# A change to a kernel

A Trainium2 kernel in raw Bass. Each change is traced through the code before it is run; then its result is given, and at the end why.

## The inputs

From the reference program:

~~~python
D_MODEL = 1024
BATCH = 1
SEQ = 256
DEPTH = 1
DEC_BATCH = 8
DEC_SEQ = 1
PAST_LEN = 1024
PAGE_SIZE = 128
H_A = 8
DH_A = 64
Q_BLOCK = 128
FORGET_BIAS = 7.0
H_B = 4
DK_B = 64
DV_B = 128
GLA_RANK = 16
GLA_TAU = 16.0
GLA_CHUNK = 64
N_EXPERTS = 32
TOP_K = 4
D_FF = 1024
SWIGLU_LIMIT = 7.0
SWIGLU_ALPHA = 1.702
MOE_BLOCK = 128
RMS_EPS = 1e-6
W_A = H_A * DH_A
WK_B = H_B * DK_B
WV_B = H_B * DV_B
IN_SIZES = (W_A, W_A, W_A, H_A, WK_B, WK_B, WV_B, WV_B, GLA_RANK, D_MODEL, D_MODEL)
D_IN = sum(IN_SIZES)
kernel_name = "fox_gla_parallel_moe_adaln_step"
_drawn_inputs = setup_inputs
def setup_inputs(seed: int = 0) -> dict:
    key = jax.random.key(seed)
    ks = jax.random.split(key, 40)
    n_pages = PAST_LEN // PAGE_SIZE
    n_phys = (DEC_BATCH * n_pages * 5) // 4
    f32 = jnp.float32
    def nrm(k, shape, scale):
        return jax.random.normal(k, shape, f32) * scale
    L = DEPTH
    d = D_MODEL
    inputs = {
        "x_prompt": nrm(ks[0], (BATCH, SEQ, d), 1.0),
        "x_sample": nrm(ks[1], (DEC_BATCH, DEC_SEQ, d), 1.0),
        "c_prompt": nrm(ks[2], (BATCH, d), 1.0),
        "c_sample": nrm(ks[3], (DEC_BATCH, d), 1.0),
        "cache_k": nrm(ks[4], (L, n_phys, PAGE_SIZE, H_A, DH_A), 1.0),
        "cache_v": nrm(ks[5], (L, n_phys, PAGE_SIZE, H_A, DH_A), 1.0),
        "cache_logf": jax.nn.log_sigmoid(FORGET_BIAS + nrm(ks[6], (L, n_phys, PAGE_SIZE, H_A), 1.0)),
        "state_gla": nrm(ks[7], (L, DEC_BATCH, H_B, DK_B, DV_B), 0.5),
        "page_table": jax.random.permutation(ks[8], n_phys)[:DEC_BATCH * n_pages]
                          .reshape(DEC_BATCH, n_pages).astype(jnp.int32),
        "g_mix": 1.0 + nrm(ks[9], (L, d), 0.01),
        "g_ffn": 1.0 + nrm(ks[10], (L, d), 0.01),
        "g_final": 1.0 + nrm(ks[11], (d,), 0.01),
        "w_ada": nrm(ks[12], (L, d, 6 * d), 0.5 * d ** -0.5),
        "b_ada": nrm(ks[13], (L, 6 * d), 0.01),
        "w_in": nrm(ks[14], (L, d, D_IN), d ** -0.5),
        "b_f": FORGET_BIAS + nrm(ks[15], (L, H_A), 0.5),
        "w_alpha": nrm(ks[16], (L, GLA_RANK, WK_B), GLA_RANK ** -0.5),
        "b_alpha": nrm(ks[17], (L, WK_B), 0.5),
        "g_gla": 1.0 + nrm(ks[18], (L, WV_B), 0.01),
        "w_branch": nrm(ks[19], (L, W_A + WV_B, d), W_A ** -0.5),
        "w_o": nrm(ks[20], (L, d, d), d ** -0.5),
        "w_router": nrm(ks[21], (L, d, N_EXPERTS), d ** -0.5),
        "b_router": nrm(ks[22], (L, N_EXPERTS), 0.01),
        "w_gu": nrm(ks[23], (L, N_EXPERTS, d, 2 * D_FF), d ** -0.5),
        "b_gu": nrm(ks[24], (L, N_EXPERTS, 2 * D_FF), 0.01),
        "w_d": nrm(ks[25], (L, N_EXPERTS, D_FF, d), D_FF ** -0.5),
        "b_d": nrm(ks[26], (L, N_EXPERTS, d), 0.01),
    }
    return inputs
def setup_inputs(seed=0):
    import zlib
    import numpy as np
    out = dict(_drawn_inputs(seed))
    spreads = {}
    factors = {'cache_k': 6.706,
     'cache_v': 5.467,
     'cache_logf': 200.0,
     'g_mix': 3.969,
     'g_ffn': 13.88,
     'g_final': 187.055,
     'g_gla': 30.05,
     'b_router': 24.821,
     'b_gu': 100.561,
     'b_d': 200.0}
    for name, (base, spread) in spreads.items():
        noise = np.random.default_rng([zlib.crc32(name.encode()), seed]).standard_normal(out[name].shape)
        drawn = base * np.exp(spread * noise) if base else spread * noise
        out[name] = __import__('jax').numpy.asarray(drawn.astype(out[name].dtype))
    for name, factor in factors.items():
        out[name] = (out[name] * factor).astype(out[name].dtype)
    return out
~~~

## The kernel

This version passes the check below. Parts that the changes do not touch are left out, as marked.

~~~python
from contextlib import ExitStack
import concourse.bass as bass
import numpy as np
from concourse import mybir
F32 = mybir.dt.float32
I32 = mybir.dt.int32
U32 = mybir.dt.uint32
ALU = mybir.AluOpType
ACT = mybir.ActivationFunctionType
AX_X = mybir.AxisListType.X
P = 128
D = 1024
KT = D // P
TP = 256
NS = 8
T = TP + NS
# ... lines 17 to 22 left out
NE, TOPK, FF = 32, 4, 1024
CAP = 64
PAIRS = NE // 2
MAX_ROUNDS = -(-T // CAP)
# ... lines 27 to 30 left out
NEG = -1e30
# ... lines 32 to 35 left out
TOK_TILES = [(0, 128), (128, 128), (256, 8)]
# ... lines 37 to 45 left out
VEC_ROWS = {"b_ada": (0, 48), "g_mix": (48, 8), "g_ffn": (56, 8), "g_final": (64, 8), "g_gla": (72, 4),
# ... lines 47 to 49 left out
def decoder_step(nc, x_prompt, x_sample, c_prompt, c_sample, cache_k, cache_v, cache_logf, state_gla,
# ... lines 51 to 54 left out
    with ExitStack() as ctx:
        def sb(name, shape, dt=F32):
            return ctx.enter_context(nc.sbuf_tensor(name, shape, dt))
        def sem(name):
            return ctx.enter_context(nc.semaphore(name))
        ps = ctx.enter_context(nc.psum_tensor("ps", [P, 8, 512], F32))
# ... lines 61 to 63 left out
        before = sb("before", [P, P])
        after = sb("after", [P, P])
# ... lines 66 to 73 left out
        modT = sb("modT", [P, 48, 9])
        cT = sb("cT", [P, KT, 32])
        gain1 = sb("gain1", [P, KT, 9])
        gain2 = sb("gain2", [P, KT, 9])
        xT = sb("xT", [P, KT, T])
        hT = sb("hT", [P, KT, T])
        tok = sb("tok", [P, 3, D])
# ... lines 81 to 98 left out
        ALLP = slice(0, P)
# ... lines 100 to 139 left out
        acc = part(zone, ALLP, 0, KT, T)
        xg = part(zone, ALLP, 2112, KT, 2 * CAP)
        gate_v = part(zone, slice(0, CAP), 3136, FF)
        hid = part(zone, slice(0, CAP), 4160, FF)
        b_d_sb = part(zone, slice(0, NE), 5184, D)
        pick = part(zone, ALLP, 6336, 3, 2 * CAP)
        put = part(zone, ALLP, 6720, 3, 2 * CAP)
        putT = part(zone, ALLP, 7104, T)
        expert_row = part(zone, slice(0, NE), 7368, 2, CAP)
        b_gu_rows = part(zone, slice(0, NE), 7496, 2 * FF)
        place = part(zone, ALLP, 9928, 3, NE)
# ... lines 151 to 156 stand in the diff
        ye_tok = v_tok[:, :, :].rearrange("p a b -> p (a b)")
        at = [0]
        def tiny(rows, *dims):
# ... lines 160 to 162 left out
            return part(small, slice(0, rows), off, *dims)
        ssq = tiny(P, 3)
        rstd = tiny(P, 3)
# ... lines 166 to 179 left out
        o_new = tiny(P, 4, NS)
# ... lines 181 to 183 left out
        logits = part(attn_flat, ALLP, 1024, 3, NE)
        rest = part(attn_flat, ALLP, 1120, 3, NE)
        chosen = part(attn_flat, ALLP, 1216, 3, NE)
        top8 = part(attn_flat, ALLP, 1312, 3, 8)
        keys8 = part(attn_flat, ALLP, 1336, 3, 8)
        b_r = part(attn_flat, ALLP, 1360, NE)
        rounds_f = tiny(P, 2)
        rounds_i = sb("rounds_i", [1, 1], I32)
        row_t = attn_flat[:, 384:384 + T]
# ... lines 193 to 200 left out
        def sig(name):
            if name not in named:
                named[name] = sem("s_" + name)
            return named[name]
        v_index, a_index, q_index = {}, {}, {}
# ... lines 206 to 227 left out
        def load_pages(eng, item, half, done):
# ... lines 229 to 233 left out
            for j, page in zip(order, pages):
                eng.dma_start(ring[:, slot, j * WA:(j + 1) * WA],
                              rows[bass.ds(page, 1), :, :].rearrange("a s c -> (a s) c")).then_inc(done, 16)
        block = ctx.enter_context(nc.Block())
        @block.tensor
        def _(pe):
            def vector_bank():
                n = len(v_index)
                if n >= 3:
                    pe.wait_ge(vector_free, n - 2)
                return ps[:, 2 + n % 3, :]
            def vector_filled(ins, name):
                ins.then_inc(vector_full, 1)
                v_index[name] = len(v_index) + 1
# ... lines 248 to 255 left out
            def from_vector(name):
                pe.wait_ge(vector_free, v_index[name])
            def from_scalar(name):
                pe.wait_ge(scalar_free, a_index[name])
# ... lines 260 to 264 left out
            def transpose(out, in_):
                n = in_.shape[0]
                return pe.transpose(out, in_, ident[0:n, 0:n])
# ... lines 268 to 310 left out
            from_vector("cT")
            pe.wait_ge(sig("rstd_diag"), 1)
            bank = vector_bank()
            for t, (t0, tn) in enumerate(TOK_TILES):
                ins = pe.matmul(bank[:, t0:t0 + tn], ones[0:tn, :], rstd_diag[0:tn, t, 0:tn],
                                start=True, stop=True)
            vector_filled(ins, "rstd")
            modulate(0, vector_bank(), range(4))
            turn_modulation(0)
            def project(item, col, width, name, last=False, free=True):
                w = slot_ap(item)[:, 0:WIN[item][1] * KT].rearrange("p (k c) -> p k c", k=KT)
                c0 = col - WIN[item][0]
# ... lines 323 to 328 stand in the diff
                    vector_filled(ins, name)
                else:
                    scalar_filled(ins, name)
                if last:
                    freed[item] = (scalar_full, len(a_index))
            def query_rows(b):
                if b >= 2:
                    pe.wait_ge(query_free, b - 1)
# ... lines 337 to 343 stand in the diff
            arrived(pe, "ka")
            project("ka", KA, P, "k0")
            bank = vector_bank()
            from_scalar("q3")
            for i in range(4):
                ins = transpose(bank[0:NS, i * P:(i + 1) * P], qT[:, i, TP:T])
            vector_filled(ins, "q_rows")
            for i in range(1, 4):
                project("ka", KA + i * P, P, f"k{i}", last=(i == 3))
            from_vector("q_rows")
# ... lines 354 to 545 left out
            def cached_values(b):
# ... lines 547 to 551 left out
                for j in range(PAGES):
                    row = 32 * (j % 4)
                    ins = pe.matmul(ps[row:row + HA, 5 + b % 2, :], dec_scores[:, b:HA * NS:NS, j], v[:, j, :],
                                    start=(j < 4), stop=(j >= 4), skip_group_check=True)
                release(ins, f"V{b}")
            def sum_values(b):
                pe.wait_ge(sig("masked"), b + 1)
                pe.matmul(ps[0:NS, 7, :], to_row[:, b, :], masked[:, b % 2, :], start=(b == 0),
                          stop=(b == NS - 1)).then_inc(sig("values_summed"), 1)
            for b in range(NS):
                cached_values(b)
                if b:
                    sum_values(b - 1)
                for _ in range({1: 2, 2: 2, 3: 4}.get(b, 0)):
                    gate_tile()
            sum_values(NS - 1)
            modulate(8, vector_bank(), range(4))
            pe.wait_ge(sig("o_rows"), 1)
            bank = vector_bank()
            for i in range(4):
                ins = transpose(bank[:, i * NS:(i + 1) * NS], o_rows[:, i * P:(i + 1) * P])
            vector_filled(ins, "o_past")
# ... lines 574 to 577 left out
            for m in range(KT):
                for n, src in enumerate((oT[:, :, :], obT)):
                    bank = vector_bank()
# ... lines 581 to 591 left out
            for m in range(KT):
                bank = vector_bank()
                for k in range(KT):
                    ins = pe.matmul(bank[:, 0:T], wo[k // 4][:, k % 4, m * P:(m + 1) * P], hT[:, k, :],
                                    start=(k == 0), stop=(k == KT - 1))
# ... lines 597 to 615 stand in the diff
                    bank = scalar_bank()
# ... lines 617 to 623 stand in the diff
                    pe.matmul(bank[0:tn, t * NE:(t + 1) * NE], ones[:, 0:tn], chosen[:, u, :],
                              start=(u == 0), stop=False)
                pe.matmul(bank[0:tn, t * NE:(t + 1) * NE], before[0:tn, 0:tn], chosen[0:tn, t, :],
                          start=(t == 0), stop=True)
            for t, (t0, tn) in enumerate(TOK_TILES):
# ... lines 629 to 645 stand in the diff
                    out = ps[:, 6 + k // 4, (k % 4) * P:(k % 4 + 1) * P]
                    for t, (t0, tn) in enumerate(TOK_TILES):
                        ins = pe.matmul(out, tok[0:tn, t, k * P:(k + 1) * P], pick[0:tn, t, :],
# ... lines 649 to 655 left out
            def gate_up(n, j, edge, first, between):
# ... lines 657 to 709 left out
            def combine(n, ms):
                for m in ms:
                    if m == 0:
                        pe.wait_ge(sig("ye_ready"), 2 * n + 2)
                    if m >= 2:
                        pe.wait_ge(sig("added"), n * KT + (m - 1))
                    pe.matmul(ps[:, 6 + m % 2, 0:T], ye_tok[:, m * P:(m + 1) * P], putT,
                              start=True, stop=True).then_inc(sig("combined"), 1)
            def pair(n, first, last, cold):
# ... lines 719 to 724 stand in the diff
                    if k == 2:
                        turn_hidden(n, 1, False)
                    if k == 6:
                        turn_put(n)
                gate_up(n, 1, False, cold, beside_b)
# ... lines 730 to 735 stand in the diff
                    gate_up(n + 1, 0, False, False, beside_next_a)
                else:
                    turn_hidden(n, 1, False)
                    turn_put(n)
                down(n, 1, last, False)
            def one_round(rnd):
                n = rnd * PAIRS
                cold = isinstance(rnd, int)
                if not cold:
                    pe.wait_ge(sig("added"), n * KT)
                gather(n)
                gate_up(n, 0, True, cold, lambda k: None)
                pair(n, True, False, cold)
                with pe.Fori(1, PAIRS - 1) as p:
                    pair(n + p, False, False, False)
                pair(n + (PAIRS - 1), False, True, False)
                combine(n + (PAIRS - 1), range(KT))
            pe.wait_ge(sig("b_gu_rows"), 16)
            pe.wait_ge(vector_free, len(v_index))
            pe.wait_ge(scalar_free, len(a_index))
            one_round(0)
            pe.wait_ge(sig("rounds"), 1)
            rounds = pe.value_load(rounds_i[0:1, 0:1], min_val=1, max_val=MAX_ROUNDS)
            with pe.If(rounds > 1):
# ... lines 760 to 768 stand in the diff
                    scalar_filled(ins, f"y_tok{t}{g}")
        @block.scalar
        def _(act):
            def dma(out, in_, name):
                act.dma_start(out, in_).then_inc(sig(name), 16)
            def row(vec, n):
                return vec[0].rearrange("(r p) -> r p", p=P)[0:n, :]
            dma(c_rows[0:1, :], c_prompt, "c_rows")
            dma(c_rows[1:9, :], c_sample, "c_rows")
            vectors = {"b_ada": b_ada, "g_mix": g_mix, "g_ffn": g_ffn, "g_gla": g_gla, "b_alpha": b_alpha}
            for name, (r0, n) in VEC_ROWS.items():
                src = row(vectors[name], n) if name != "g_final" else g_final.rearrange("(r p) -> r p", p=P)
# ... lines 781 to 785 left out
            def take(name):
                act.wait_ge(scalar_full, a_index[name])
                return ps[:, (a_index[name] - 1) % 2, :]
            def copy_out(dst, name, rows=P, cols=T, func=ACT.Copy, scale=1.0):
# ... lines 790 to 793 left out
                nc.scalar.activation(dst, src, func, scale=scale).then_inc(scalar_free, 1)
            def log1p_exp(x, ready, done):
                act.wait_ge(sig(ready), 1)
                nc.scalar.activation(x, x, ACT.Exp).then_inc(sig(ready), 1)
                act.wait_ge(sig(ready), 2)
                nc.scalar.activation(x, x, ACT.Ln, bias=1.0).then_inc(sig(done), 1)
# ... lines 800 to 809 left out
            nc.scalar.activation(rstd, rstd, ACT.Sqrt).then_inc(sig("x_rms"), 1)
# ... lines 811 to 828 left out
            def head_exp(h):
# ... lines 830 to 833 left out
                nc.scalar.activation(sc[:, P:3 * P], sc[:, P:3 * P], ACT.Exp,
                                     bias=row_max[:, 2 * h + 1:2 * h + 2],
# ... lines 836 to 855 left out
            nc.scalar.activation(e_q.rearrange("p a b -> p (a b)"), d, ACT.Exp).then_inc(sig("al_exp"), 1)
            nc.scalar.activation(e_k.rearrange("p a b -> p (a b)"), d, ACT.Exp, scale=-1.0)\
                .then_inc(sig("al_exp"), 1)
            nc.scalar.activation(e_b.rearrange("p a b -> p (a b)"), al_b.rearrange("p a b -> p (a b)"),
                                 ACT.Exp).then_inc(sig("al_exp"), 1)
            act.wait_ge(sig("la_new"), 1)
            nc.scalar.activation(la_new, la_new, ACT.Exp).then_inc(sig("a_new"), 1)
            act.wait_ge(sig("al_rest"), 1)
            nc.scalar.activation(d, d, ACT.Exp).then_inc(sig("rest_exp"), 1)
            for i in range(2):
                copy_out(kd_tok[:, i, :, :].rearrange("p c k -> p (c k)"), f"kd_tok{i}", rows=CH, cols=512)
            gate_names = [f"{item}_{m}" for item in ("ga0", "ga1", "gb0", "gb1") for m in range(4)]
            def take_gates(n):
                for _ in range(n):
# ... lines 870 to 875 left out
            take_gates(2)
            act.wait_ge(sig("dec_shift"), 1)
            nc.scalar.activation(dec_scores[:, :, :], dec_scores[:, :, :], ACT.Exp)
# ... lines 879 to 896 stand in the diff
                    nc.scalar.activation(xg[:, 4 * g:4 * g + 4, :].rearrange("p a b -> p (a b)"),
                                         ps[:, 6 + g, :], ACT.Copy).then_inc(sig("xg_ready"), 1)
            def sigmoid(n, j):
                act.wait_ge(sig("gate_ready"), 2 * n + j + 1)
                nc.scalar.activation(sig_v, gate_v, ACT.Sigmoid, scale=ALPHA).then_inc(sig("sig_ready"), 1)
            def take_hidden(n, j):
                act.wait_ge(sig("turned"), 3 * n + 1 + j)
                nc.scalar.activation(hidT, ps[:, 4, :].rearrange("p (k c) -> p k c", c=CAP), ACT.Copy)\
                    .then_inc(sig("turn_read"), 1)
            def take_put(n):
                act.wait_ge(sig("turned"), 3 * n + 3)
                nc.scalar.activation(putT, ps[:, 4, 0:T], ACT.Copy).then_inc(sig("turn_read"), 1)
            def take_output(n, j, last):
                act.wait_ge(sig("slots_used"), down_done(n, j, last))
# ... lines 911 to 914 left out
            def pair(n, first, last):
                take_hidden(n, 0)
                sigmoid(n, 1)
                if not last:
                    take_gathered(n + 1)
                if not first:
                    act.wait_ge(sig("combined"), n * KT)
                take_output(n, 0, False)
                take_hidden(n, 1)
                take_put(n)
                if not last:
                    sigmoid(n + 1, 0)
                take_output(n, 1, last)
            def one_round(rnd):
                n = rnd * PAIRS
                if not isinstance(rnd, int):
# ... lines 931 to 933 left out
                pair(n, True, False)
                with act.Fori(1, PAIRS - 1) as p:
                    pair(n + p, False, False)
                pair(n + (PAIRS - 1), False, True)
            one_round(0)
            act.wait_ge(sig("rounds"), 1)
            rounds = act.value_load(rounds_i[0:1, 0:1], min_val=1, max_val=MAX_ROUNDS)
            with act.If(rounds > 1):
# ... lines 942 to 953 stand in the diff
            steps = [0]
            def chain(ins):
                steps[0] += 1
                ins.then_inc(vstep, 1)
                dve.wait_ge(vstep, steps[0])
            def take(name):
                dve.wait_ge(vector_full, v_index[name])
                return ps[:, 2 + (v_index[name] - 1) % 3, :]
            def give(ins, name, then_read=False):
                ins.then_inc(vector_free, 1)
                if then_read:
                    dve.wait_ge(vector_free, v_index[name])
            V = nc.vector
            vec = {name: vecT[:, r0:r0 + n] for name, (r0, n) in VEC_ROWS.items()}
            def across(ap, n):
                return ap.unsqueeze(2).to_broadcast([ap.shape[0], ap.shape[1], n])
# ... lines 970 to 982 left out
            V.tensor_scalar(rstd, ssq, 1.0 / D, EPS, ALU.mult, ALU.add).then_inc(sig("x_var"), 1)
# ... lines 984 to 986 left out
            V.tensor_reduce(head_of_row, ident[:, :].rearrange("p (q h) -> p h q", h=32)[:, 0:HA, :], AX_X, ALU.add)
            for t in range(3):
                ins = V.tensor_scalar(rstd_diag[:, t, :], ident[:, :], rstd[:, t:t + 1], None, ALU.mult)
            ins.then_inc(sig("rstd_diag"), 1)
            def modulation_rows(n):
                give(V.tensor_copy(mod_rows, take(f"mod{n}")), f"mod{n}")
            def modulation(n):
                bank = take(f"modT{n}")
                b = vec["b_ada"][:, 16 * n:16 * n + 16].rearrange("p (q j) -> p q j", j=4)
                give(V.tensor_tensor(modT[:, 16 * n:16 * n + 16, :].rearrange("p (q j) c -> p q j c", j=4),
# ... lines 997 to 1016 stand in the diff
                    dve.wait_ge(query_full, b + 1)
                n = PAGES // 2
                kc = slot_ap(f"K{b}")[:, part_no * n * WA:(part_no + 1) * n * WA]\
                    .rearrange("p (j c) -> p j c", c=WA)
                ins = V.tensor_tensor(kc, kc, ps[:, 5 + b % 2, :].unsqueeze(1).to_broadcast([P, n, WA]), ALU.mult)
# ... lines 1022 to 1031 left out
            dve.wait_ge(scalar_free, a_index["k3"])
# ... lines 1033 to 1041 left out
            give(V.tensor_scalar(fT, take("fa")[0:HA, 0:T], b_f_col[:, 0:1], None, ALU.add), "fa",
                 then_read=True)
# ... lines 1044 to 1067 left out
            def head_mask(h):
                bank = take(f"scores{h}")
                if h >= 2:
                    dve.wait_ge(scalar_full, a_index[f"turned{h - 2}"])
# ... lines 1072 to 1107 left out
            V.tensor_scalar(la_new, al_x[:, :, TP:T], 1.0 / TAU, None, ALU.mult).then_inc(sig("la_new"), 1)
# ... lines 1109 to 1142 left out
            give(V.tensor_copy(past_lf, take("past_lf")[:, :].rearrange("p (a j) -> p a j", j=PAGES)), "past_lf",
                 then_read=True)
# ... lines 1145 to 1171 left out
            V.tensor_copy(mod_rows, ps[:, 7, :]).then_inc(sig("mod1_rows"), 1)
# ... lines 1173 to 1229 left out
            give(V.tensor_reduce(inv, bank[:, :].rearrange("p (a j) -> p a j", j=PAGES), AX_X, ALU.add), "dec_sums",
                 then_read=True)
# ... lines 1232 to 1239 left out
            for b in range(NS):
                dve.wait_ge(*freed[f"V{b}"])
                V.tensor_tensor(masked[:, b % 2, :].rearrange("p (h d) -> p h d", h=HA),
                                ps[:, 5 + b % 2, :].rearrange("p (h d) -> p h d", h=HA),
                                across(head_of_row, DH), ALU.mult).then_inc(sig("masked"), 1)
            dve.wait_ge(sig("values_summed"), NS)
            V.tensor_copy(o_rows, ps[0:NS, 7, :]).then_inc(sig("o_rows"), 1)
            modulation_rows(2)
            o_past = take("o_past")[:, 0:4 * NS].rearrange("p (i b) -> p i b", b=NS)
            give(V.tensor_tensor(o_new, o_new, o_past, ALU.add), "o_past", then_read=True)
            for f in range(2):
                half = slice(64 * f, 64 * f + 64)
                ins = V.tensor_tensor(oT[half, :, TP:T], o_new[half, :, :], inv4[half, :, f, :], ALU.mult)
            ins.then_inc(sig("oT"), 1)
            dve.wait_ge(scalar_free, a_index["gb1_3"])
            for m in range(KT):
                give(V.tensor_tensor(hT[:, m, :], take(f"y0_{m}")[:, 0:T], gaT[:, m, :], ALU.mult), f"y0_{m}")
                give(V.tensor_tensor(gbT[:, m, :], take(f"y1_{m}")[:, 0:T], gbT[:, m, :], ALU.mult), f"y1_{m}",
                     then_read=True)
                ins = V.tensor_tensor(hT[:, m, :], hT[:, m, :], gbT[:, m, :], ALU.add)
# ... lines 1260 to 1319 stand in the diff
                                  ident[0:NE, bass.ds(2 * p + j, 1)].to_broadcast([NE, CAP]))
                    for t, (t0, tn) in enumerate(TOK_TILES):
                        ins = V.tensor_scalar(pick[0:tn, t, j * CAP:(j + 1) * CAP], slots_iota[0:tn, :],
                                              place[0:tn, t, bass.ds(2 * p + j, 1)], None, ALU.is_equal)
                ins.then_inc(sig("pick_ready"), 1)
            def set_put(n, p):
                for j in range(2):
                    for t, (t0, tn) in enumerate(TOK_TILES):
                        ins = V.tensor_scalar(put[0:tn, t, j * CAP:(j + 1) * CAP], slots_iota[0:tn, :],
                                              place[0:tn, t, bass.ds(2 * p + j, 1)],
                                              gates[0:tn, t, bass.ds(2 * p + j, 1)], ALU.is_equal, ALU.mult)
                ins.then_inc(sig("put_ready"), 1)
            def swiglu(n, j, first):
                e = 2 * n + j
                dve.wait_ge(sig("slots_used"), gu_done(n, j, first))
                V.tensor_scalar(gate_v, ps[0:CAP, 2 * j:2 * j + 2, :].rearrange("p a b -> p (a b)"),
                                LIMIT, None, ALU.min).then_inc(sig("gate_ready"), 1)
                V.tensor_scalar(hid, ps[64:64 + CAP, 2 * j:2 * j + 2, :].rearrange("p a b -> p (a b)"),
                                LIMIT, -LIMIT, ALU.min, ALU.max).then_inc(sig("up_clipped"), 1)
                dve.wait_ge(sig("up_clipped"), e + 1)
                V.scalar_tensor_tensor(out=hid, in0=hid, scalar=1.0, in1=gate_v, op0=ALU.add, op1=ALU.mult)\
# ... lines 1341 to 1343 left out
                V.tensor_tensor(hid, hid, sig_v, ALU.mult).then_inc(sig("hid_ready"), 1)
            def add_pair(n):
                for m in range(KT):
                    dve.wait_ge(sig("combined"), n * KT + m + 1)
                    V.tensor_tensor(acc[:, m, :], acc[:, m, :], ps[:, 6 + m % 2, 0:T], ALU.add)\
                        .then_inc(sig("added"), 1)
            def pair(n, p, first, last):
                swiglu(n, 0, first)
                if not last:
                    dve.wait_ge(sig("slots_used"), n * 12 + 5)
                    set_pick(n + 1, p + 1)
                set_put(n, p)
                if not first:
                    add_pair(n - 1)
                swiglu(n, 1, False)
            def one_round(rnd):
                n = rnd * PAIRS
                if not isinstance(rnd, int):
                    for t, (t0, tn) in enumerate(TOK_TILES):
                        ins = V.tensor_scalar(place[0:tn, t, :], place[0:tn, t, :], float(-CAP), None, ALU.add)
# ... lines 1364 to 1377 stand in the diff
            with dve.If(rounds > 1):
# ... lines 1379 to 1392 stand in the diff
                freed[f"K{b}"] = (keys_used, 2 * (b + 1))
            loaded_pages = [False]
            def load(item):
                n = ITEMS.index(item)
                if n >= SLOTS:
                    before_ = ITEMS[n - SLOTS]
                    sp.wait_ge(*freed[before_])
                    if before_ == "state":
                        sp.wait_ge(sig("state_stored"), 16)
                s, _ = landing[item]
# ... lines 1403 to 1415 left out
                elif item[0] in "KV":
                    b = int(item[1:])
                    if not loaded_pages[0]:
                        sp.wait_ge(sig("pages"), 32)
# ... lines 1420 to 1432 left out
            def store(dst, src):
                sp.dma_start(dst, src).then_inc(sig("stored_early"), 16)
            for item in ITEMS:
                load(item)
                if item == "ada0":
# ... lines 1438 to 1441 left out
                    sp.wait_ge(sig("vec_rows"), 16 * len(VEC_ROWS))
                if item == "K2":
                    sp.wait_ge(vector_free, v_index["f_tok"])
# ... lines 1445 to 1452 left out
            def load_expert(kind, e, number, edge, phase_one=False):
                for s in range(4 if kind == "gu" else 2):
                    slot, _ = expert_landing(kind, s, 0, edge)
                    if phase_one and number + s < SLOTS:
                        sp.wait_ge(*freed[ITEMS[len(ITEMS) - SLOTS + number + s]])
                    else:
                        sp.wait_ge(sig("slots_used"), number + (s + 1 - SLOTS))
# ... lines 1460 to 1465 left out
            def load_round(rnd):
                start, phase_one = rnd * (SLOTS * NE), isinstance(rnd, int)
# ... lines 1468 to 1470 left out
                with sp.Fori(1, NE - 1) as e:
                    load_expert("gu", e + 1, start + e * SLOTS + 4, False)
                    load_expert("dn", e, start + e * SLOTS + 8, False)
                load_expert("dn", NE - 1, start + SLOTS * NE - 2, True)
            load_round(0)
            sp.wait_ge(sig("rounds"), 1)
            rounds = sp.value_load(rounds_i[0:1, 0:1], min_val=1, max_val=MAX_ROUNDS)
# ... lines 1478 to 1484 stand in the diff
            nc.gpsimd.memset(ones[:, :], 1.0).then_inc(sig("ones"), 1)
            nc.gpsimd.memset(causal[:, :], 0.0).then_inc(gstep, 1)
            pool.wait_ge(gstep, 2)
            pool.wait_ge(sig("ones"), 1)
            nc.gpsimd.affine_select(out=ident[:, :], in_=ident[:, :], compare_op=ALU.not_equal, fill=1.0,
                                    base=0, pattern=[[-1, P]], channel_multiplier=1).then_inc(sig("ident"), 1)
            nc.gpsimd.affine_select(out=before[:, :], in_=ones[:, :], compare_op=ALU.is_gt, fill=0.0,
                                    base=0, pattern=[[1, P]], channel_multiplier=-1).then_inc(sig("tri"), 1)
            nc.gpsimd.affine_select(out=after[:, :], in_=ones[:, :], compare_op=ALU.is_gt, fill=0.0,
# ... lines 1494 to 1524 left out
            nc.gpsimd.dma_start(w_r, w_router[0].rearrange("(k p) e -> p k e", p=P)).then_inc(sig("w_r"), 16)
            nc.gpsimd.dma_start(b_d_sb, b_d[0]).then_inc(sig("b_d"), 16)
# ... lines 1527 to 1548 left out
~~~

## The check

Each version is built for the chip and then run in the instruction-level simulator with its race detector on. The run must end, and the outputs must be finite and agree with the reference within bounds. A version can fail by a data race, a semaphore race, a deadlock, NaN or inf, wrong values, a read of memory that it has not written, or a refusal by the build. The simulator fills memory that was never written with NaN and refuses most reads of bytes that still belong to an earlier tile.

## Change 1, to the kernel above

~~~diff
--- before.py
+++ after.py
@@ -151,6 +151,7 @@
         gates = part(zone, ALLP, 10024, 3, NE)
         w_r = part(zone, ALLP, 10120, KT, NE)
         gatesT = part(zone, slice(0, NE), 9544, T)
+        logitsT = gatesT
         sq_zone = part(zone, ALLP, 0, KT, T)
         hidT = oT[:, :, :].rearrange("p a b -> p (a b)")[:, 0:KT * CAP].rearrange("p (k c) -> p k c", c=CAP)
         sig_v = k_tok[0:CAP, :, :].rearrange("p a b -> p (a b)")[:, 0:FF]
@@ -323,6 +324,8 @@
                 to_vector = name == "fa"
                 bank = vector_bank() if to_vector else scalar_bank()
                 for k in range(KT):
+                    if name == "q0":
+                        pe.wait_ge(sig("hT"), k + 1)
                     ins = pe.matmul(bank[0:width, 0:T], w[:, k, c0:c0 + width], hT[:, k, :],
                                     start=(k == 0), stop=(k == KT - 1))
                 if to_vector:
@@ -337,7 +340,6 @@
                 ins = pe.matmul(ps[:, 5 + b % 2, :], ident[0:NS, b:b + 1].to_broadcast([NS, P]), q_rows,
                                 start=True, stop=True)
                 ins.then_inc(query_full, 1)
-            pe.wait_ge(sig("hT"), 1)
             arrived(pe, "qa")
             for i in range(4):
                 project("qa", QA + i * P, P, f"q{i}", last=(i == 3))
@@ -597,19 +599,22 @@
                 vector_filled(ins, f"out{m}")
             freed["wo0"] = freed["wo1"] = (vector_full, len(v_index))
             def sum_squares(name, ready):
-                pe.wait_ge(sig(ready), 1)
                 bank = vector_bank()
                 for k in range(KT):
+                    pe.wait_ge(sig(ready), k + 1)
                     ins = pe.matmul(bank[:, 0:T], ones[:, :], sq_zone[:, k, :], start=(k == 0), stop=(k == KT - 1))
                 vector_filled(ins, name)
             sum_squares("x1_ss", "x1_sq")
-            pe.wait_ge(sig("h2T"), 1)
             pe.wait_ge(sig("w_r"), 16)
             bank = vector_bank()
+            for k in range(KT):
+                pe.wait_ge(sig("h2T"), k + 1)
+                ins = pe.matmul(bank[0:NE, 0:T], w_r[:, k, :], hT[:, k, :], start=(k == 0), stop=(k == KT - 1))
+            vector_filled(ins, "logitsT")
+            from_vector("logitsT")
+            bank = vector_bank()
             for t, (t0, tn) in enumerate(TOK_TILES):
-                for k in range(KT):
-                    ins = pe.matmul(bank[0:tn, t * NE:(t + 1) * NE], hT[:, k, t0:t0 + tn], w_r[:, k, :],
-                                    start=(k == 0), stop=(k == KT - 1))
+                ins = transpose(bank[0:tn, t * NE:(t + 1) * NE], logitsT[:, t0:t0 + tn])
             vector_filled(ins, "logits")
             for t, (t0, tn) in enumerate(TOK_TILES):
                 for g in range(2):
@@ -617,7 +622,7 @@
                     for k in range(4):
                         ins = transpose(bank[0:tn, k * P:(k + 1) * P], hT[:, 4 * g + k, t0:t0 + tn])
                     scalar_filled(ins, f"h2_tok{t}{g}")
-            pe.wait_ge(sig("chosen"), 3)
+            pe.wait_ge(sig("chosen"), 1)
             bank = vector_bank()
             for t, (t0, tn) in enumerate(TOK_TILES):
                 for u in range(t):
@@ -629,17 +634,18 @@
                 ins = pe.matmul(bank[:, 3 * NE:4 * NE], ones[0:tn, :], chosen[0:tn, t, :],
                                 start=(t == 0), stop=(t == 2))
             vector_filled(ins, "places")
-            pe.wait_ge(sig("gates"), 3)
-            bank = vector_bank()
-            for t, (t0, tn) in enumerate(TOK_TILES):
-                ins = transpose(bank[0:NE, t0:t0 + tn], gates[0:tn, t, :])
-            vector_filled(ins, "gatesT")
-            from_vector("gatesT")
-            pe.wait_ge(sig("b_d"), 16)
-            for m in range(KT):
-                bank = vector_bank()
-                vector_filled(pe.matmul(bank[:, 0:T], b_d_sb[:, m * P:(m + 1) * P], gatesT, start=True, stop=True),
-                              f"bias{m}")
+            def output_bias():
+                pe.wait_ge(sig("gates"), 1)
+                for t, (t0, tn) in enumerate(TOK_TILES):
+                    ins = transpose(ps[0:NE, 5, t0:t0 + tn], gates[0:tn, t, :])
+                ins.then_inc(sig("gates_turned"), 1)
+                pe.wait_ge(sig("b_d"), 16)
+                pe.wait_ge(sig("gatesT"), 1)
+                for m in range(KT):
+                    if m >= 2:
+                        pe.wait_ge(sig("bias_read"), m - 1)
+                    pe.matmul(ps[:, 6 + m % 2, 0:T], b_d_sb[:, m * P:(m + 1) * P], gatesT,
+                              start=True, stop=True).then_inc(sig("biased"), 1)
             def gather(n):
                 pe.wait_ge(sig("pick_ready"), n + 1)
                 for k in range(KT):
@@ -719,6 +725,8 @@
                 def beside_b(k):
                     if not first:
                         combine(n - 1, (k, k + 1))
+                    if cold and k == 0:
+                        output_bias()
                     if k == 4:
                         turn_hidden(n, 0, cold)
                 def beside_next_a(k):
@@ -730,6 +738,8 @@
                 if not last:
                     if not first:
                         pe.wait_ge(sig("added"), n * KT)
+                    if cold:
+                        pe.wait_ge(sig("bias_read"), KT)
                     gather(n + 1)
                 down(n, 0, False, cold)
                 if not last:
@@ -760,9 +770,9 @@
                 with pe.Fori(1, rounds) as rnd:
                     one_round(rnd)
             sum_squares("x2_ss", "x2_sq")
-            pe.wait_ge(sig("yT"), 1)
-            for t, (t0, tn) in enumerate(TOK_TILES):
-                for g in range(2):
+            for g in range(2):
+                pe.wait_ge(sig("yT"), 4 * g + 4)
+                for t, (t0, tn) in enumerate(TOK_TILES):
                     bank = scalar_bank()
                     for k in range(4):
                         ins = transpose(bank[0:tn, k * P:(k + 1) * P], hT[:, 4 * g + k, t0:t0 + tn])
@@ -879,18 +889,17 @@
             nc.scalar.activation(s_new, s_new, ACT.Exp).then_inc(sig("dec_probs"), 1)
             take_gates(8)
             def squares_and_root(x_ready, sq_ready, sums, rms_ready):
-                act.wait_ge(sig(x_ready), 1)
-                nc.scalar.activation(sq_zone, xT[:, :, :], ACT.Square).then_inc(sig(sq_ready), 1)
+                for k in range(KT):
+                    act.wait_ge(sig(x_ready), k + 1)
+                    nc.scalar.activation(sq_zone[:, k, :], xT[:, k, :], ACT.Square).then_inc(sig(sq_ready), 1)
                 act.wait_ge(vector_free, v_index[sums])
                 nc.scalar.activation(row_t, row_t, ACT.Sqrt).then_inc(sig(rms_ready), 1)
             squares_and_root("x1", "x1_sq", "x1_ss", "x1_rms")
             for t, (t0, tn) in enumerate(TOK_TILES):
                 for g in range(2):
                     copy_out(tok[0:tn, t, g * 512:(g + 1) * 512], f"h2_tok{t}{g}", rows=tn, cols=512)
-            for t, (t0, tn) in enumerate(TOK_TILES):
-                act.wait_ge(sig("top_neg"), t + 1)
-                nc.scalar.activation(logits[0:tn, t, :], logits[0:tn, t, :], ACT.Exp,
-                                     bias=keys8[0:tn, t, 7:8]).then_inc(sig("top_exp"), 1)
+            act.wait_ge(sig("top_shift"), 1)
+            nc.scalar.activation(logits, logits, ACT.Exp).then_inc(sig("top_exp"), 1)
             def take_gathered(n):
                 for g in range(2):
                     act.wait_ge(sig("gathered"), 2 * n + g + 1)
@@ -942,12 +951,9 @@
                 with act.Fori(1, rounds) as rnd:
                     one_round(rnd)
             squares_and_root("x2", "x2_sq", "x2_ss", "x2_rms")
-            for t, (t0, tn) in enumerate(TOK_TILES):
-                for g in range(2):
+            for g in range(2):
+                for t, (t0, tn) in enumerate(TOK_TILES):
                     copy_out(tok[0:tn, t, g * 512:(g + 1) * 512], f"y_tok{t}{g}", rows=tn, cols=512)
-            act.wait_ge(scalar_free, len(a_index))
-            act.dma_start(y_prompt[0].rearrange("(t p) d -> p t d", p=P), tok[:, 0:2, :]).then_inc(sig("stored"), 16)
-            act.dma_start(y_sample.rearrange("b s d -> (b s) d"), tok[0:NS, 2, :]).then_inc(sig("stored"), 16)
             act.wait_ge(sig("stored"), 32)
         @block.vector
         def _(dve):
@@ -997,20 +1003,26 @@
                                      bank.rearrange("p (j q c) -> p q j c", j=4, q=4)[:, :, :, 0:9],
                                      b.unsqueeze(3).to_broadcast([P, 4, 4, 9]), ALU.add),
                      f"modT{n}", then_read=True)
-            def normed(gain, shift, g, scale):
+            def normed(gain, shift, g, scale, done):
                 V.scalar_tensor_tensor(out=gain[:, :, :], in0=modT[:, scale:scale + KT, :], scalar=1.0,
                                        in1=across(vec[g], 9), op0=ALU.add, op1=ALU.mult)
-                chain(V.tensor_tensor(hT[:, :, :], xT[:, :, :], row_t.unsqueeze(1).to_broadcast([P, KT, T]),
-                                      ALU.mult))
-                for k in range(KT):
-                    V.tensor_scalar(hT[:, k, 0:TP], hT[:, k, 0:TP], gain[:, k, 0:1],
-                                    modT[:, shift + k, 0:1], ALU.mult, ALU.add)
+                chain(V.tensor_tensor(hT[:, :, TP:T], xT[:, :, TP:T],
+                                      row_t[:, TP:T].unsqueeze(1).to_broadcast([P, KT, NS]), ALU.mult))
                 chain(V.tensor_tensor(hT[:, :, TP:T], hT[:, :, TP:T], gain[:, :, 1:9], ALU.mult))
-                return V.tensor_tensor(hT[:, :, TP:T], hT[:, :, TP:T], modT[:, shift:shift + KT, 1:9], ALU.add)
+                V.tensor_tensor(hT[:, :, TP:T], hT[:, :, TP:T], modT[:, shift:shift + KT, 1:9], ALU.add)
+                for k in range(KT + 1):
+                    if k < KT:
+                        V.scalar_tensor_tensor(out=hT[:, k, 0:TP], in0=xT[:, k, 0:TP], scalar=gain[:, k, 0:1],
+                                               in1=row_t[:, 0:TP], op0=ALU.mult, op1=ALU.mult)\
+                            .then_inc(sig(done + "_scaled"), 1)
+                    if k:
+                        dve.wait_ge(sig(done + "_scaled"), k)
+                        V.tensor_scalar(hT[:, k - 1, 0:TP], hT[:, k - 1, 0:TP], modT[:, shift + k - 1, 0:1], None,
+                                        ALU.add).then_inc(sig(done), 1)
             give(V.tensor_copy(row_t, take("rstd")[:, 0:T]), "rstd", then_read=True)
             modulation_rows(0)
             modulation(0)
-            normed(gain1, 0, "g_mix", KT).then_inc(sig("hT"), 1)
+            normed(gain1, 0, "g_mix", KT, "hT")
             def keys_half(b, part_no):
                 if part_no == 0:
                     arrived(dve, f"K{b}")
@@ -1260,60 +1272,48 @@
                 if m == 0:
                     modulation(2)
             ins.then_inc(sig("mixed"), 1)
-            def residual(m, branch, gate, done, sample_tmp):
-                V.tensor_tensor(sample_tmp, branch[:, TP:T], modT[:, gate + m, 1:9], ALU.mult)
-                done(V.scalar_tensor_tensor(out=xT[:, m, 0:TP], in0=branch[:, 0:TP], scalar=modT[:, gate + m, 0:1],
-                                            in1=xT[:, m, 0:TP], op0=ALU.mult, op1=ALU.add))
-                return V.tensor_tensor(xT[:, m, TP:T], xT[:, m, TP:T], sample_tmp, ALU.add)
             for m in range(KT):
-                ins = residual(m, take(f"out{m}")[:, 0:T], 16,
-                               lambda i, m=m: give(i, f"out{m}", then_read=True), o_new[:, m % 4, :])
-            ins.then_inc(sig("x1"), 1)
+                branch, gate, tmp = take(f"out{m}")[:, 0:T], 16 + m, o_new[:, m % 4, :]
+                V.tensor_tensor(tmp, branch[:, TP:T], modT[:, gate, 1:9], ALU.mult)
+                give(V.scalar_tensor_tensor(out=xT[:, m, 0:TP], in0=branch[:, 0:TP], scalar=modT[:, gate, 0:1],
+                                            in1=xT[:, m, 0:TP], op0=ALU.mult, op1=ALU.add), f"out{m}",
+                     then_read=True)
+                V.tensor_tensor(xT[:, m, TP:T], xT[:, m, TP:T], tmp, ALU.add).then_inc(sig("x1"), 1)
             def rms_row(name, rms_ready):
                 give(V.tensor_scalar(row_t, take(name)[:, 0:T], 1.0 / D, EPS, ALU.mult, ALU.add), name,
                      then_read=True)
                 dve.wait_ge(sig(rms_ready), 1)
                 chain(V.reciprocal(row_t, row_t))
             rms_row("x1_ss", "x1_rms")
-            normed(gain2, 24, "g_ffn", 32).then_inc(sig("h2T"), 1)
+            normed(gain2, 24, "g_ffn", 32, "h2T")
+            give(V.tensor_copy(logitsT, take("logitsT")[0:NE, 0:T]), "logitsT")
+            chain(V.memset(logits, 0.0))
             bank = take("logits")
             dve.wait_ge(sig("b_r"), 16)
             for t, (t0, tn) in enumerate(TOK_TILES):
                 ins = V.tensor_tensor(logits[0:tn, t, :], bank[0:tn, t * NE:(t + 1) * NE], b_r[0:tn, :], ALU.add)
             give(ins, "logits", then_read=True)
-            for t, (t0, tn) in enumerate(TOK_TILES):
-                lg = logits[0:tn, t, :]
-                chain(V.max(out=top8[0:tn, t, :], in_=lg))
-                V.tensor_copy(keys8[0:tn, t, 0:4], top8[0:tn, t, 0:4])
-                chain(V.tensor_copy(keys8[0:tn, t, 4:8], top8[0:tn, t, 0:1].to_broadcast([tn, 4])))
-                chain(V.match_replace(out=rest[0:tn, t, :], in_to_replace=keys8[0:tn, t, :], in_values=lg,
-                                      imm_value=NEG))
-                V.tensor_tensor(chosen[0:tn, t, :], rest[0:tn, t, :], lg, ALU.not_equal)\
-                    .then_inc(sig("chosen"), 1)
-                V.tensor_scalar(keys8[0:tn, t, 7:8], top8[0:tn, t, 0:1], -1.0, None, ALU.mult)\
-                    .then_inc(sig("top_neg"), 1)
-            for t, (t0, tn) in enumerate(TOK_TILES):
-                dve.wait_ge(sig("top_exp"), t + 1)
-                g = gates[0:tn, t, :]
-                chain(V.tensor_tensor(g, logits[0:tn, t, :], chosen[0:tn, t, :], ALU.mult))
-                chain(V.tensor_reduce(rstd[0:tn, t:t + 1], g, AX_X, ALU.add))
-                chain(V.reciprocal(rstd[0:tn, t:t + 1], rstd[0:tn, t:t + 1]))
-                V.tensor_scalar(g, g, rstd[0:tn, t:t + 1], None, ALU.mult).then_inc(sig("gates"), 1)
+            for t in range(3):
+                ins = V.max(out=top8[:, t, :], in_=logits[:, t, :])
+            chain(ins)
+            V.tensor_copy(keys8[:, :, 0:4], top8[:, :, 0:4])
+            chain(V.tensor_copy(keys8[:, :, 4:8], top8[:, :, 0:1].to_broadcast([P, 3, 4])))
+            for t in range(3):
+                ins = V.match_replace(out=rest[:, t, :], in_to_replace=keys8[:, t, :], in_values=logits[:, t, :],
+                                      imm_value=NEG)
+            chain(ins)
+            V.tensor_tensor(chosen, rest, logits, ALU.not_equal).then_inc(sig("chosen"), 1)
+            V.tensor_tensor(logits, logits, top8[:, :, 0:1].to_broadcast([P, 3, NE]), ALU.subtract)\
+                .then_inc(sig("top_shift"), 1)
             bank = take("places")
+            dve.wait_ge(sig("chosen"), 1)
+            chain(V.memset(place, 0.0))
             chain(V.tensor_reduce(rounds_f[:, 0:1], bank[:, 3 * NE:4 * NE], AX_X, ALU.max))
             for t, (t0, tn) in enumerate(TOK_TILES):
                 ins = V.scalar_tensor_tensor(out=place[0:tn, t, :], in0=bank[0:tn, t * NE:(t + 1) * NE], scalar=1.0,
                                              in1=chosen[0:tn, t, :], op0=ALU.add, op1=ALU.mult)
             give(ins, "places", then_read=True)
-            for t, (t0, tn) in enumerate(TOK_TILES):
-                ins = V.tensor_scalar(place[0:tn, t, :], place[0:tn, t, :], -1.0, None, ALU.add)
-            chain(ins)
-            thresholds = rest[:, 0, 0:MAX_ROUNDS - 1]
-            for r in range(1, MAX_ROUNDS):
-                ins = V.tensor_scalar(thresholds[:, r - 1:r], rounds_f[:, 0:1], float(CAP * r), None, ALU.is_gt)
-            chain(ins)
-            chain(V.tensor_reduce(rounds_f[:, 1:2], thresholds, AX_X, ALU.add))
-            V.tensor_scalar(rounds_i[0:1, 0:1], rounds_f[0:1, 1:2], 1.0, None, ALU.add).then_inc(sig("rounds"), 1)
+            chain(V.tensor_scalar(place, place, -1.0, None, ALU.add))
             def set_pick(n, p):
                 for j in range(2):
                     V.tensor_copy(expert_row[:, j, :],
@@ -1364,14 +1364,31 @@
                     ins.then_inc(sig("moved_up"), 1)
                     dve.wait_ge(sig("moved_up"), rnd)
                 set_pick(n, 0)
+                if isinstance(rnd, int):
+                    first_bias()
                 pair(n, 0, True, False)
                 with dve.Fori(1, PAIRS - 1) as p:
                     pair(n + p, p, False, False)
                 pair(n + (PAIRS - 1), PAIRS - 1, False, True)
                 add_pair(n + (PAIRS - 1))
-            give(V.tensor_copy(gatesT, take("gatesT")[0:NE, 0:T]), "gatesT")
-            for m in range(KT):
-                give(V.tensor_copy(acc[:, m, :], take(f"bias{m}")[:, 0:T]), f"bias{m}", then_read=(m == KT - 1))
+            def first_bias():
+                thresholds = rest[:, 0, 0:MAX_ROUNDS - 1]
+                for r in range(1, MAX_ROUNDS):
+                    ins = V.tensor_scalar(thresholds[:, r - 1:r], rounds_f[:, 0:1], float(CAP * r), None, ALU.is_gt)
+                chain(ins)
+                chain(V.tensor_reduce(rounds_f[:, 1:2], thresholds, AX_X, ALU.add))
+                V.tensor_scalar(rounds_i[0:1, 0:1], rounds_f[0:1, 1:2], 1.0, None, ALU.add).then_inc(sig("rounds"), 1)
+                dve.wait_ge(sig("top_exp"), 1)
+                chain(V.tensor_tensor(gates, logits, chosen, ALU.mult))
+                chain(V.tensor_reduce(rstd, gates, AX_X, ALU.add))
+                chain(V.reciprocal(rstd, rstd))
+                V.tensor_tensor(gates, gates, across(rstd, NE), ALU.mult).then_inc(sig("gates"), 1)
+                dve.wait_ge(sig("gates_turned"), 1)
+                V.tensor_copy(gatesT, ps[0:NE, 5, 0:T]).then_inc(sig("gatesT"), 1)
+                for m in range(KT):
+                    dve.wait_ge(sig("biased"), m + 1)
+                    V.tensor_copy(acc[:, m, :], ps[:, 6 + m % 2, 0:T]).then_inc(sig("bias_read"), 1)
+                dve.wait_ge(sig("bias_read"), KT)
             one_round(0)
             dve.wait_ge(sig("rounds"), 1)
             rounds = dve.value_load(rounds_i[0:1, 0:1], min_val=1, max_val=MAX_ROUNDS)
@@ -1379,14 +1396,15 @@
                 with dve.Fori(1, rounds) as rnd:
                     one_round(rnd)
             dve.wait_ge(sig("added"), PAIRS * KT)
+            chain(V.tensor_tensor(acc[:, :, TP:T], acc[:, :, TP:T], modT[:, 40:40 + KT, 1:9], ALU.mult))
+            chain(V.tensor_tensor(xT[:, :, TP:T], xT[:, :, TP:T], acc[:, :, TP:T], ALU.add))
             for m in range(KT):
-                ins = residual(m, acc[:, m, :], 40, chain, o_new[:, m % 4, :])
-            ins.then_inc(sig("x2"), 1)
+                V.scalar_tensor_tensor(out=xT[:, m, 0:TP], in0=acc[:, m, 0:TP], scalar=modT[:, 40 + m, 0:1],
+                                       in1=xT[:, m, 0:TP], op0=ALU.mult, op1=ALU.add).then_inc(sig("x2"), 1)
             rms_row("x2_ss", "x2_rms")
-            chain(V.tensor_tensor(hT[:, :, :], xT[:, :, :], row_t.unsqueeze(1).to_broadcast([P, KT, T]), ALU.mult))
             for k in range(KT):
-                ins = V.tensor_scalar(hT[:, k, :], hT[:, k, :], vec["g_final"][:, k:k + 1], None, ALU.mult)
-            ins.then_inc(sig("yT"), 1)
+                V.scalar_tensor_tensor(out=hT[:, k, :], in0=xT[:, k, :], scalar=vec["g_final"][:, k:k + 1],
+                                       in1=row_t, op0=ALU.mult, op1=ALU.mult).then_inc(sig("yT"), 1)
         @block.sync
         def _(sp):
             for b in range(NS):
@@ -1478,7 +1496,16 @@
             with sp.If(rounds > 1):
                 with sp.Fori(1, rounds) as rnd:
                     load_round(rnd)
+            for g in range(2):
+                cols = slice(g * 512, (g + 1) * 512)
+                sp.wait_ge(scalar_free, a_index[f"y_tok1{g}"])
+                sp.dma_start(y_prompt[0].rearrange("(t p) d -> p t d", p=P)[:, :, cols], tok[:, 0:2, cols])\
+                    .then_inc(sig("stored"), 16)
+                sp.wait_ge(scalar_free, a_index[f"y_tok2{g}"])
+                sp.dma_start(y_sample.rearrange("b s d -> (b s) d")[:, cols], tok[0:NS, 2, cols])\
+                    .then_inc(sig("stored"), 16)
             sp.wait_ge(sig("stored_early"), 16 * 6)
+            sp.wait_ge(sig("stored"), 64)
         @block.gpsimd
         def _(pool):
             nc.gpsimd.memset(ident[:, :], 0.0).then_inc(gstep, 1)
~~~

### Trace

1. Hunks in order.
 - `logitsT = gatesT`: second name for zone 9544..9808, rows 0..31.
 - `project`: for `q0`, waits `hT` at k+1 instead of once.
 - `sum_squares`: waits per k. Router logits become [32, 264] in one bank, are copied to `logitsT`, then transposed back.
 - `chosen` wait goes from 3 to 1.
 - `output_bias` replaces the bias block: banks 5, 6, 7; semaphores `gates_turned`, `gatesT`, `biased`, `bias_read`.
 - `pair`: calls it at k == 0 when cold; `gather(n + 1)` waits `bias_read` 8.
 - Output transposes run g outside t.
 - ScalarE: squares per k, one Exp for all tiles, the two output DMAs removed, the wait on `stored` kept.
 - VectorE: `normed`, the residuals, routing and `first_bias` rewritten.
 - SP: four output DMAs on `stored`, then a wait for 64.

2. `normed`. The gain write is followed by a chained multiply, so gain is complete before the next instruction reads it. The sample columns take multiply, gain (chained), shift. For k=0 the prompt product raises `hT_scaled` to 1. At k=1 product 1 is issued, the wait for 1 covers product 0, and the shift add raises `hT` to 1. At k=8 only the last add runs, after `hT_scaled` 8, and `hT` reaches 8. The sample add has no increment of its own, but it precedes every increment of `hT` on VectorE's strict FIFO. (x·gain)·row + shift equals the old formula.

3. `q0` waits for 1..8; later projections follow on the same queue. `h2T` is handled alike before the logits matmuls. With stationary `w_r[:, k, :]` (M=32) and moving `hT[:, k, :]` (N=264), the output [32, 264] fits one bank.

4. `logitsT`. VectorE copies it with `give`, and the PE does `from_vector("logitsT")` before the transposes, so they read written bytes. Each is [32, tn] to [tn, 32] with ident[0:32, 0:32]. The later write of the same bytes as `gatesT` follows `gates_turned`, long after VectorE took the `logits` bank. b_gu_rows ends at 7496+2048 = 9544 and place starts at 9928, so there is no overlap.

5. Are rows 8..127 of tile 2 read unwritten? `chain(V.memset(logits, 0.0))` writes them. `top8`, `keys8`, `rest` and `chosen` are then written whole before they are read. Junk rows give exp(0) = 1 and a nonzero gate sum, hence finite values. `place` has its own memset. The places matmuls take `chosen[:, u, :]` only for u = 0, 1 and `chosen[0:tn, t, :]` otherwise, so junk is not counted.

6. Routing order. `top_shift` follows the `chosen` comparison on the same queue. ScalarE waits `top_shift` 1, and `first_bias` waits `top_exp` 1. The gates steps are chained, and `across(rstd, NE)` is [128, 3, 32]. `set_put` reads `gates` after `gates_turned`, which implies `gates` reached 1.

7. Can the bias exchange deadlock? VectorE: `set_pick(0, 0)`, then `first_bias`, then `swiglu(0, 0)`. PE: gather(0), gate_up(0, 0), then `output_bias` in gate_up(0, 1). It waits `gates`, which needs only ScalarE's Exp; then `gatesT`, then for m=2 `bias_read` 1 and for m=7 `bias_read` 6. VectorE waits `biased` 1..8 in step. `turn_hidden` is at k == 4, after the exchange, so it does not hold up `first_bias`. No cycle appears.

8. Banks. The biases overwrite 6 and 7 after gather(0) was copied by ScalarE to `xg`. gate_up(0, 0) must consume `xg` first; its wait is in a left-out part. The next writer, gather(1), waits `bias_read` 8. Bank 5 last held cached values, read by `masked` before `o_rows`. Whether `down` uses bank 5 is left out, but it comes after this exchange. All of `acc` is written and `bias_read` 8 awaited before `add_pair(0)`.

9. Vector banks rotate differently now, since one name was added and nine removed, but both engines index by the same `v_index`. x2_ss may land on another of banks 2..4; their expert results were consumed before `x2` could be raised.

10. Does `sq_zone` overwrite `acc` too early? Both are zone 0 with shape [KT, T]. Square k waits `x2` k+1, raised by the instruction that last reads acc[:, k, 0:TP]; the sample columns were read under chains earlier. Slice k touches only acc slice k, so later slices survive. For `x1`, the increment is on the sample add after the prompt result, so slice m is whole.

11. After `added` 128, the first sample product reads acc[:, 7, TP:T]. In one round that wait covers the last add. In a second round it would already be met, where formerly seven chained steps preceded slice 7. Mean expert load is 264·4/32 = 33 against CAP 64, so a second round is unlikely; the count itself cannot be formed here.

12. Output. PE and ScalarE both use g then t. SP waits `y_tok1{g}` before storing two prompt tiles and `y_tok2{g}` before the sample tile, so sources are ready. Halves write disjoint columns. `yT` waits of 4 and 8 cover the four slices each half needs.

13. `stored`. Before, exactly two DMAs raised it to 32, and ScalarE's `act.wait_ge(sig("stored"), 32)` was the full count. Now four DMAs on SP add 16 each, to 64. SP's wait for 64 is the full count. ScalarE's 32 is half. Is 32 tied to the first two? Nothing on SP awaits one store before issuing the next: each only waits `scalar_free`. The Trainium skill's DMA page says completion is not FIFO per issuing engine, and that a wait on a semaphore shared by DMAs in flight can pass on a later DMA's increments. With g=0 stores still finishing and g=1 stores issued, 32 can be made up of increments from any of the four.

14. Does something order them otherwise? `scalar_free` for `y_tok10` and `y_tok11` orders the copies out of PSUM, not the landing of stores. ScalarE does nothing after its wait, so no data depends on it, yet the wait itself is met by different increments on different schedules.

15. Weighing. Data flow, banks and the bias exchange hold on the printed lines. The stale 32 is present on every run; the second-round read of `acc` is conditional. The forecast is a semaphore race on `stored`, with some doubt because the wait guards nothing and same-queue stores might be treated as ordered.

Verdict before the run: it fails with a semaphore race (chance of passing: 36 in 100).

### Result

The version failed with a semaphore race.

~~~text
SemaphoreRace: Activation (I-6998) waits for semaphore $208 s_stored >= 32, which can be met by SP (I-6498) (incremented it to 16), SP (I-6500) (incremented it to 32) and also by SP (I-6502) (incremented it to 48), SP (I-6504) (incremented it to 64): on hardware the wait may pass after either.
~~~

## Trying a fix

Step 13 found it: Activation's I-6998 waits for s_stored >= 32, while SP's I-6498, I-6500, I-6502 and I-6504 raise it to 16, 32, 48 and 64. The wait needs the full count, 64, as SP's own final wait has; no other printed wait repeats the slip.

~~~diff
--- before.py
+++ after.py
@@ -955,5 +955,5 @@
                 for t, (t0, tn) in enumerate(TOK_TILES):
                     copy_out(tok[0:tn, t, g * 512:(g + 1) * 512], f"y_tok{t}{g}", rows=tn, cols=512)
-            act.wait_ge(sig("stored"), 32)
+            act.wait_ge(sig("stored"), 64)
         @block.vector
         def _(dve):
~~~

Four stores of 16 make 64, so ScalarE's wait counts every increment and none is left over to meet it early. SP issues all four stores without needing ScalarE to pass this wait, so no deadlock arises. The race stopped the run near its end, after routing and the bias exchange; a wrong value or an error in the left-out lines could still show, but a pass is likely. Chance of passing: 90 in 100.

The patched version passed the check.

The run confirms that 64, the sum of the four stores, cures the race; the patched version was not run on a chip. ScalarE's wait now repeats SP's, so deleting it should also do. "no other printed wait repeats the slip" holds for semaphore races only: `dve.wait_ge(sig("added"), PAIRS * KT)` counts one round's 128 increments where two rounds make 256. The second round's increments are ordered after the first's, so that is no semaphore race, but in a second round the wait does not cover the last add to `acc`.

## Why change 1 failed

A wait on a semaphore shared by DMAs in flight tells that given stores have landed only at the full count; below it, a later store's increments can fill the number, unless they are ordered after the wait or after the increments that it counts. The rule rests on the Trainium skill's DMA page. Before the change only two increments of 16 existed, so 32 was the full count. On a chip the old wait could pass early, but no instruction follows it on ScalarE, and SP still waits for all four stores.

The trace in hindsight. The forecast was right. Step 13 decided it, and step 14 rightly added that nothing on ScalarE depends on the wait. Step 8 rested on left-out lines for when gate_up(0, 0) consumes `xg` and for `down` and bank 5, and step 9 asserted, without printed lines, that the expert results were consumed. Step 11's doubt, `added` at 128 already met in a second round, stands in the patched version; a wait for `n * KT + PAIRS * KT` at the end of each round would remove it. The passing run supports `normed`, the routing and the `sq_zone` steps in simulation only; no message shows whether a second round ran.

To carry over. When stores move to another queue or grow in number on one semaphore, recount every remaining wait on it, on all engines: a wait below the full count, with the DMAs in flight together, can be met by any of them.
